# A change to a kernel

A Trainium2 kernel in raw Bass. Each change is traced through the code before it is run; then its result is given, and at the end why.

## The inputs

From the reference program:

~~~python
D_MODEL = 2048
BATCH = 1
SEQ = 256
DEPTH = 2
N_MIXERS = 2
PLE_DIM = 256
CONV_K = 31
FFN_CONV_K = 3
D_FF = 5632
DIFF_HEAD_DIM = 128
DIFF_HEADS = D_MODEL // (2 * DIFF_HEAD_DIM)
Q_BLOCK = 128
N_CONV_LAYERS = (DEPTH + 1) // 2
N_ATTN_LAYERS = DEPTH // 2
RMS_EPS = 1e-6
LN_EPS = 1e-5
MASK_VALUE = -1e30
kernel_name = "hybrid_conformer_conv_diff_attn_convffn"
_drawn_inputs = setup_inputs
def setup_inputs(seed: int = 0) -> dict:
    key = jax.random.key(seed)
    ks = jax.random.split(key, 32)
    D, F, dh = D_MODEL, D_FF, DIFF_HEAD_DIM
    na, nb = N_CONV_LAYERS, N_ATTN_LAYERS
    nrm = lambda k, shape, s: jax.random.normal(k, shape, jnp.float32) * s
    gain = lambda k, shape: 1.0 + 0.05 * jax.random.normal(k, shape, jnp.float32)
    return {
        "x": nrm(ks[0], (BATCH, SEQ, D), 1.0),
        "p": nrm(ks[1], (DEPTH, BATCH, SEQ, PLE_DIM), 1.0),
        "pre_mix_g": gain(ks[2], (DEPTH, D)),
        "post_mix_g": gain(ks[3], (DEPTH, D)),
        "conv_w_pw1": nrm(ks[4], (na, D, 2 * D), D ** -0.5),
        "conv_b_pw1": nrm(ks[5], (na, 2 * D), 0.02),
        "conv_w_dw": nrm(ks[6], (na, CONV_K, D), CONV_K ** -0.5),
        "conv_b_dw": nrm(ks[7], (na, D), 0.02),
        "conv_ln_g": gain(ks[8], (na, D)),
        "conv_ln_b": nrm(ks[9], (na, D), 0.02),
        "conv_w_pw2": nrm(ks[10], (na, D, D), D ** -0.5),
        "conv_b_pw2": nrm(ks[11], (na, D), 0.02),
        "attn_w_qkv": nrm(ks[12], (nb, D, 3 * D), D ** -0.5),
        "attn_lambda_q1": nrm(ks[13], (nb, dh), 0.1),
        "attn_lambda_k1": nrm(ks[14], (nb, dh), 0.1),
        "attn_lambda_q2": nrm(ks[15], (nb, dh), 0.1),
        "attn_lambda_k2": nrm(ks[16], (nb, dh), 0.1),
        "attn_subln_g": gain(ks[17], (nb, 2 * dh)),
        "attn_w_o": nrm(ks[18], (nb, D, D), D ** -0.5),
        "pre_ffn_g": gain(ks[19], (DEPTH, D)),
        "post_ffn_g": gain(ks[20], (DEPTH, D)),
        "ffn_w_in": nrm(ks[21], (DEPTH, D, 2 * F), D ** -0.5),
        "ffn_w_dw": nrm(ks[22], (DEPTH, FFN_CONV_K, 2 * F), FFN_CONV_K ** -0.5),
        "ffn_w_out": nrm(ks[23], (DEPTH, F, D), F ** -0.5),
        "ple_pre_g": gain(ks[24], (DEPTH, D)),
        "ple_w_gate": nrm(ks[25], (DEPTH, D, D), D ** -0.5),
        "ple_b_gate": nrm(ks[26], (DEPTH, D), 0.02),
        "ple_w_proj": nrm(ks[27], (DEPTH, PLE_DIM, D), PLE_DIM ** -0.5),
        "ple_post_g": gain(ks[28], (DEPTH, D)),
    }
def setup_inputs(seed=0):
    import zlib
    import numpy as np
    out = dict(_drawn_inputs(seed))
    spreads = {}
    factors = {'attn_lambda_q1': 64.0,
     'attn_lambda_k1': 54.752,
     'attn_subln_g': 2.691,
     'ple_pre_g': 4.48,
     'ple_b_gate': 24.143,
     'attn_lambda_q2': 6.281,
     'attn_lambda_k2': 6.853}
    for name, (base, spread) in spreads.items():
        noise = np.random.default_rng([zlib.crc32(name.encode()), seed]).standard_normal(out[name].shape)
        drawn = base * np.exp(spread * noise) if base else spread * noise
        out[name] = __import__('jax').numpy.asarray(drawn.astype(out[name].dtype))
    for name, factor in factors.items():
        out[name] = (out[name] * factor).astype(out[name].dtype)
    return out
~~~

## The kernel

This version passes the check below. Parts that the changes do not touch are left out, as marked.

~~~python
import math
from contextlib import ExitStack
import concourse.bass as bass
from concourse import mybir
F32 = mybir.dt.float32
F32R = mybir.dt.float32r
ALU = mybir.AluOpType
ACT = mybir.ActivationFunctionType
AX_X = mybir.AxisListType.X
P = 128
RING = 4
UNIT_KT = 2
UNIT_N = 512
PAIR_N = UNIT_N // 2
# ... lines 15 to 19 left out
        self.sem, self.n, self.loop = sem, 0, None
# ... lines 21 to 25 left out
    def enter(self, i, per):
        self.loop = (i, per, self.n)
    def leave(self, count):
        _, per, start = self.loop
        assert self.n - start == per, (self.n - start, per)
        self.n, self.loop = start + per * count, None
def plus(i, per, k):
    return k if i is None else i * per + k
def trunk(nc, t, out):
    D = t["x"].shape[2]
    T = t["x"].shape[1]
    FF = t["ffn_w_out"].shape[1]
    DEPTH = t["p"].shape[0]
    PLE = t["p"].shape[3]
    CK = t["conv_w_dw"].shape[1]
    FK = t["ffn_w_dw"].shape[1]
    DH = t["attn_lambda_q1"].shape[1]
    HEADS = D // (2 * DH)
    KT = D // P
    FT = FF // P
    HALVES = T // P
    NC = D // UNIT_N
    UPC = KT // UNIT_KT
    FUPC = FT // UNIT_KT
    PIECES = NC * HALVES
    assert (DH, HALVES, FK, PLE, UPC, FUPC, DEPTH) == (P, 2, 3, 2 * P, 8, 22, 2)
    LAMBDA_INIT = 0.8 - 0.6 * math.exp(-0.3 * 1)
    SCALE = DH ** -0.5
# ... lines 54 to 60 stand in the diff
    SLOT_OF = (6, 10, 7, 11, 0, 4, 8, 1, 2, 3, 5, 9)
    EARLY = (2, 2)
    place, UNITS = {}, 0
# ... lines 64 to 67 left out
        place[name] = UNITS
# ... lines 69 to 75 left out
    sets_before = {"up0": 0, "qk": CH_FFN, "up1": CH_FFN + CH_QK}
    ADD = {"mix0": 0, "ffn0": 1, "ple0": 2, "mix1": 3, "ffn1": 4, "ple1": 5}
    LEFT = {"ln": 0, "ffn0": 1, "ple0": 2, "mix1": 3, "attn": 4, "ffn1": 5, "ple1": 6}
    HNORM = {"mix0": 0, "ffn0": 1, "ple0": 2, "mix1": 3, "ffn1": 4, "ple1": 5}
    ON_PE = (0, 2, 1)
    ON_DVE = (4, 6, 3, 5, 7)
    BLOCKS, PV_LAG = HEADS * HALVES, 6
    STEPS = BLOCKS + 2
    V_START = 2
    BPC = BLOCKS // NC
    V_POS = [V_START + a * (NC * UPC - 2 - V_START) // (STEPS - 1) for a in range(STEPS)]
    V_NEW = [b - a for a, b in zip([0] + V_POS, V_POS)]
    V_COPY = {next(a for a in range(STEPS) if V_POS[a] >= UPC * (c + 1)): c for c in range(NC - 1)}
    arena = -(-nc.sbuf_base // 32) * 32
# ... lines 90 to 103 left out
    ident = sb("ident", [P, P])
    ones = sb("ones", [P, P])
    p_rows = sb("p_rows", [P, HALVES, PLE])
    p_x = sb("p_x", [P, PLE // P, 2, T], F32R)
# ... lines 108 to 111 left out
    rstd = sb("rstd", [P, HALVES])
# ... lines 113 to 132 left out
    for layer in range(DEPTH):
# ... lines 134 to 144 left out
    def tenant(at, name, shape, dt=F32):
        assert at % 32 == 0
        return nc.alloc_sbuf_tensor_at(name, shape, dt, offset=at)
# ... lines 148 to 171 left out
    y_kept = tenant(x_at + nbytes([P, KT, T]), "y_kept", [P, PIECES, UNIT_N])
    x32 = tenant(x_at, "x32", [P, KT, T])
# ... lines 174 to 180 stand in the diff
    z_early = tenant(arena + 16 * SLOT, "z_early", [P, HALVES, EARLY[1] * UNIT_N])
    sig = tenant(arena + 9 * SLOT, "sig", [P, HALVES, UNIT_N])
    bias = tenant(arena + 14 * SLOT, "bias", [P, D])
    qk = tenant(arena, "qk", [P, HEADS, 4, T])
# ... lines 185 to 194 left out
    with ctx:
        def sem(name):
            return ctx.enter_context(nc.semaphore(name))
        ps = ctx.enter_context(nc.psum_tensor("ps", [P, 8, UNIT_N], F32))
        tiles = ps[:].rearrange("p b (k t) -> p (b k) t", t=T)
# ... lines 200 to 203 left out
        units_used = sem("units_used")
        set_free = sem("set_free")
        consts_landed = {name: sem(f"consts_landed_{name}") for name in ("first", "second", "pool")}
# ... lines 207 to 219 left out
        turned = sem("turned")
        x_hi = sem("x_hi")
        x_ready = sem("x_ready")
# ... lines 223 to 227 left out
        h_updated = sem("h_updated")
# ... lines 229 to 263 left out
        mid_ready = sem("mid_ready")
# ... lines 265 to 271 stand in the diff
        early_ready = sem("early_ready")
# ... lines 273 to 276 left out
        v_ready = sem("v_ready")
# ... lines 278 to 282 left out
        w_t_ready = sem("w_t_ready")
        pv_done = sem("pv_done")
        o_copied = sem("o_copied")
# ... lines 286 to 289 left out
        out_stored = sem("out_stored")
# ... lines 291 to 298 stand in the diff
            return u + RING
# ... lines 300 to 342 left out
            def token_stage(name, w, units, chunks_per_loop=1):
                wv = w.rearrange("(k p) n -> p k n", p=P)
                with sp.Fori(0, w.shape[1] // (UNIT_N * chunks_per_loop)) as i:
                    for n in range(chunks_per_loop * units):
                        cc, j = divmod(n, units)
                        u = place[name] + n
                        columns = bass.ds(i * (chunks_per_loop * UNIT_N) + cc * UNIT_N, UNIT_N)
                        load(i, chunks_per_loop * units, u,
                             [(raw[:, u % RING, q], wv[:, UNIT_KT * j + q, columns]) for q in range(UNIT_KT)])
# ... lines 352 to 430 left out
        def _(pool):
# ... lines 432 to 460 left out
            pool.wait_ge(early_ready, EARLY[0])
            pool.dma_start(z_saved[0][:], z_early[:]).then_inc(early_stored, 16)
            power(rstd[:], meansq[:], HALVES)
            for layer in range(DEPTH):
                if layer == 1:
                    pool.wait_ge(early_ready, EARLY[0] + EARLY[1])
                    pool.dma_start(z_saved[1][:], z_early[:]).then_inc(early_stored, 16)
# ... lines 468 to 474 stand in the diff
                    nc.gpsimd.affine_select(out=mask[:, P:T], in_=mask[:, P:T], compare_op=ALU.is_ge, fill=MASK, base=0,
# ... lines 476 to 500 left out
        def _(act):
            act.sem_inc(stats_done, 1)
            act.sem_inc(hstats_done, 1)
            def split(i, per, first, n):
                for u in range(first, first + n):
                    act.wait_ge(landed[u % RING], plus(i, 32 * per // RING, 32 * (u // RING + 1)))
                    act.wait_ge(units_used, plus(i, per, slot_free(u)))
                    nc.scalar.copy(w_hi[:, u % RING], raw[:, u % RING]).then_inc(hi_split, 1)
            def chunk(i, per, first, post, tail=0, done=0):
                n = UPC - max(tail, 1)
                split(i, per, first + RING + done, n - done)
                post()
                split(i, per, first + RING + n, UPC - tail - n)
            def col(name, k=0):
                return cols[:, bass.ds(k + col_at[name], 1)]
            def h_squares(norm, add=None, pieces=range(PIECES)):
                for n in pieces:
                    c, half, columns = piece(n)
                    if add is None:
                        act.wait_ge(x_landed[c], 32)
                    else:
                        act.wait_ge(h_updated, PIECES * ADD[add] + n + 1)
                    act.wait_ge(hstats_done, PIECES * HNORM[norm] + n + 1)
                    nc.scalar.activation(h_sink[:], h[:, half, columns], ACT.Square,
# ... lines 525 to 532 stand in the diff
                    made(half)
# ... lines 534 to 551 stand in the diff
                split(None, 0, first + 4, 1)
                x_high(left, scale, range(8, KT))
# ... lines 554 to 558 left out
            def keep_rstd(n, bank=6):
                act.wait_ge(spread, n)
                nc.scalar.copy(rstd_all[:], ps[:, bank, 0:T]).then_inc(rstd_all_ready, 1)
            def keep_columns(some):
                for g in some:
# ... lines 564 to 566 left out
                    bank, at = column_bank(g)
# ... lines 568 to 647 left out
            def token_stage(name, add, biases=False, done=0):
                def post(i, c):
                    end = place[name] + UPC * (c + 1 if i is None else 1 + peeled)
                    def made(half):
                        if biases:
                            act.wait_ge(biased, c * HALVES + (half + 1))
                        else:
                            wait_chunk(act, name, c, half, plus(i, UPC, used(end)))
                    y_squares(c * HALVES + PIECES * ADD[add], lambda half: ps[:, c * HALVES + half], c, made)
                peeled = int(done > 0)
                if done:
# ... lines 659 to 676 stand in the diff
# ... lines 677 to 681 left out
                        act.wait_ge(units_used, plus(i, per, used(first + UPC)))
                        nc.scalar.copy(qk[:, c], ps[:, 4 * s:4 * s + 4, T:2 * T]).then_inc(low_copied, 1)
# ... lines 684 to 720 left out
                    head_gain = lambda kt: lam[:, 6 + kt % 2:7 + kt % 2]
                    for a in range(STEPS):
# ... lines 723 to 727 left out
                        if a < BLOCKS:
                            exponentials(a)
# ... lines 730 to 745 stand in the diff
# ... lines 746 to 749 left out
                def up_chunk(i, c, s):
                    per, first = 2 * UPC, place[f"up{layer}"] + UPC * s
                    def ahead(k):
                        split(i, per, first + UPC + RING + k, 1)
                    split(i, per, first + 2 * RING, RING)
                    act.wait_ge(units_used, plus(i, per, used(first + UPC)))
# ... lines 756 to 759 left out
                    for f in range(4):
                        ins = nc.scalar.activation(acc[:, f], ext[:, f, 0:T], ACT.Copy,
                                                   scale=col(f"ffn_tap{layer}0", c * 2 + (f if f < 2 else FT + f - 2)))
# ... lines 763 to 802 left out
                    def post():
                        sigmoid(c)
                        squares(c)
# ... lines 806 to 813 left out
                if last:
# ... lines 815 to 818 left out
                    for k, n in enumerate(ON_PE):
                        _, half, columns = piece(n)
# ... lines 821 to 823 left out
                        act.dma_start(out[0].rearrange("(h p) n -> p h n", p=P)[:, half, columns],
                                      h[:, half, columns]).then_inc(out_stored, 16)
        @block.vector
        def _(dve):
            dve.sem_inc(split_done, RING)
            dve.sem_inc(set_free, 2)
# ... lines 830 to 832 left out
            def split(i, per, first, n):
                for u in range(first, first + n):
                    dve.wait_ge(hi_split, plus(i, per, u + 1))
# ... lines 836 to 846 stand in the diff
# ... lines 847 to 849 left out
# ... lines 850 to 857 stand in the diff
                for half in range(HALVES):
                    dve.wait_ge(stats_done, k + (half + 2))
                    if last and half == HALVES - 1:
                        inverse_root(stat, D)
                    part = piece_of(half)
                    if kept is None:
                        step.mark(nc.vector.tensor_tensor(part, part, gain[:, bass.ds(c * UNIT_N, UNIT_N)], ALU.mult))
                    else:
                        nc.vector.tensor_tensor(kept(half), part, gain[:, bass.ds(c * UNIT_N, UNIT_N)], ALU.mult).then_inc(moved, 1)
            def residual(source, pieces):
                for n in pieces:
# ... lines 869 to 886 stand in the diff
                dve.wait_ge(rstd_ready, stats[0])
                residual(source, range(PIECES // 2))
                x_low(left, scale, range(0, 4))
                split(None, 0, first + 1, 1)
# ... lines 891 to 901 stand in the diff
                dve.wait_ge(rstd_ready, stats[0])
            def diagonals(source):
                for half in range(HALVES):
                    nc.vector.tensor_scalar(diag[:, half], ident[:], source(half), None, ALU.mult).then_inc(diag_ready, 1)
# ... lines 906 to 908 left out
            def add_bias(c, made, product, dst, scale=None):
                for half in range(HALVES):
                    made(half)
                    rows = bias[:, bass.ds(c * UNIT_N, UNIT_N)]
                    if scale is None:
                        ins = nc.vector.tensor_tensor(dst(half), product(half), rows, ALU.add)
# ... lines 915 to 922 stand in the diff
                if kt % 2 == 0:
                    dve.wait_ge(x_turned, kt // 2 + 1)
                nc.vector.tensor_scalar(x32[:, kt], tiles[:, KT // 2 + kt % (KT // 2)], col("pre_mix_g", kt), None,
                                        ALU.mult).then_inc(x32_ready, 1)
            dve.wait_ge(hstats_done, PIECES * (HNORM["mix0"] + 1) + 1)
# ... lines 928 to 1061 left out
            split(None, 0, RING + 1, 1)
# ... lines 1063 to 1069 stand in the diff
                def post(i, c):
                    bank = lambda half: ps[:, c * HALVES + half]
# ... lines 1072 to 1094 stand in the diff
                        split(i, per, first + 2 * RING, RING)
                        if i is None and c == 0:
                            dve.wait_ge(rstd_all_ready, 3)
                        dve.wait_ge(low_copied, c + (sets_before["qk"] + 1))
# ... lines 1099 to 1102 left out
                        nc.vector.tensor_tensor(qk[:, c], qk[:, c], rstd_tiles, ALU.mult).then_inc(set_free, 1)
# ... lines 1104 to 1155 left out
                    def head_norm(c):
                        dve.wait_ge(rstd_ready, stats[0])
                        dve.wait_ge(o_copied, BPC * (c + 1))
                        for half in range(HALVES):
                            part = hn[:, half, UNIT_N * c:UNIT_N * (c + 1)].rearrange("p (a e) -> p a e", e=2 * DH)
                            nc.vector.tensor_tensor(part, part, orstd[:, 2 * c:2 * c + 2, half].unsqueeze(2).to_broadcast([P, 2, 2 * DH]),
                                                    ALU.mult).then_inc(hn_ready, 1)
                    head_gain = lambda kt: lam[:, 6 + kt % 2:7 + kt % 2]
                    dve.wait_ge(early_stored, 32)
                    for a in range(STEPS):
# ... lines 1166 to 1172 left out
                        c, k = divmod(a - PV_LAG - 1, BPC)
                        if c >= 1 and k == 0:
# ... lines 1175 to 1187 stand in the diff
                    x_low("attn", head_gain, range(8, 12))
# ... lines 1189 to 1196 stand in the diff
                    dve.wait_ge(p_hi, layer + 1)
                    nc.vector.tensor_tensor(p_x[:, :, 1], tiles[:, 14:16], p_x[:, :, 0].bitcast(F32),
# ... lines 1199 to 1202 left out
                def up_chunk(i, c, s):
                    per, first = 2 * UPC, place[f"up{layer}"] + UPC * s
                    number = c + (layer * CH_FFN + 1)
                    def ahead(k):
                        split(i, per, first + UPC + RING + k, 1)
# ... lines 1208 to 1320 left out
        def _(pe):
            pe.sem_inc(units_used, RING)
            mm = nc.tensor.matmul
            def turn(n_before, chunks):
                for c in chunks:
                    pe.wait_ge(hn_ready, n_before + HALVES * (c + 1))
                    for half in range(HALVES):
# ... lines 1328 to 1335 stand in the diff
                        kt += 4 * c
                        if n == 0:
                            pe.wait_ge(h_updated, PIECES * ADD[add] + HALVES * c + 1)
                        if n == 2:
                            pe.wait_ge(h_updated, PIECES * ADD[add] + HALVES * (c + 1))
                        ins = nc.tensor.transpose(tiles[:, turned_at(left, kt), P * half:P * (half + 1)], h[:, half, P * kt:P * (kt + 1)], ident[:])
                    ins.then_inc(turned, HALVES)
            def spread_statistic(bank, n):
                pe.wait_ge(diag_ready, 2 * n)
                for half in range(HALVES):
# ... lines 1346 to 1357 stand in the diff
                            ins = mm(ps[:, 4 * s + f, 0:T], w_lo[:, u % RING, q, columns], x[:, kt, 0],
# ... lines 1359 to 1374 stand in the diff
                feature_chunk(None, 0, name, 0, 0, left, 0, between)
# ... lines 1376 to 1379 left out
            def half_unit(u, bank, kts, operand, start, stop, half):
                for q, kt in enumerate(kts):
                    hi, lo = (operand[:, kt, a, P * half:P * (half + 1)] for a in range(2))
                    first, last = start and q == 0, stop and q == UNIT_KT - 1
# ... lines 1384 to 1390 left out
            def token_unit(u, bank, kts, operand, start, stop, between=lambda: None):
                half_unit(u, bank, kts, operand, start, stop, 0)
                between()
                half_unit(u, bank, kts, operand, start, stop, 1)
            def token_chunk(i, first, bank, left=None, between=lambda j: None, start_with=4):
                for j in range(UPC):
                    u = first + j
                    if left is not None:
                        pe.wait_ge(x_ready, KT * LEFT[left] + max(2 * j + 2, start_with))
                    pe.wait_ge(split_done, plus(i, UPC, is_split(u)))
                    token_unit(u, bank, (2 * j, 2 * j + 1), x, j == 0, j == UPC - 1)
                    between(j)
            def token_stage(name, left, start_with=4):
                with pe.Fori(0, NC) as i:
                    token_chunk(i, place[name], lambda half: ps[:, i * HALVES + half], left, start_with=start_with)
# ... lines 1406 to 1433 left out
            def keep_warm(n, bank):
                for _ in range(n):
                    mm(ps[:, bank, 0:P], ident[:], ident[:], start=True, stop=True)
# ... lines 1437 to 1517 left out
            def project_early(c, half):
                for k in range(PLE // P):
                    ins = mm(ps[:, 5 - 2 * c + half], p_32[:, k, P * half:P * (half + 1)], w_early[:, c, k],
                             start=k == 0, stop=k == PLE // P - 1)
                return ins
            pe.wait_ge(early_loaded, 16 * EARLY[0])
# ... lines 1524 to 1527 left out
            project_early(1, 1).then_inc(early_made, 1)
            token_chunk(None, place["pw2"], lambda half: ps[:, half], "ln", start_with=2)
            pe.wait_ge(early_ready, EARLY[0])
            with pe.Fori(0, NC - 1) as i:
                token_chunk(i, place["pw2"] + UPC, lambda half: ps[:, (i + 1) * HALVES + half])
            for layer in range(DEPTH):
                if layer == 1:
# ... lines 1535 to 1547 stand in the diff
                            pe.wait_ge(rstd_all_ready, 3)
                    feature_stage("qk", "mix1", CH_QK, between_qk)
                    def v_units(units):
                        for n in units:
                            c, j = divmod(n, UPC)
                            if j == 0 and c >= 2:
                                pe.wait_ge(v_ready, c - 1)
# ... lines 1555 to 1557 left out
                    def weighted_sum(b, bank):
                        head = b // 2
                        for k in range(b % 2 + 1):
                            ins = mm(ps[:, bank, 0:2 * DH], w_t[:, head, b % 2 + k], v_sb[:, k, 2 * DH * head:2 * DH * (head + 1)],
                                     start=k == 0, stop=k == b % 2)
                        ins.then_inc(pv_done, 1)
                    pe.wait_ge(set_free, sets_before["qk"] + CH_QK + 1)
                    for a in range(STEPS):
# ... lines 1566 to 1576 left out
                        if a >= 2:
                            d = a - 2
                            pe.wait_ge(wts_ready, d + 1)
                            if d:
                                pe.wait_ge(w_t_ready, d)
# ... lines 1582 to 1584 left out
                        if a >= PV_LAG:
                            d = a - PV_LAG
                            pe.wait_ge(v_ready, d // BPC + 1)
                            pe.wait_ge(w_t_ready, d + 1)
# ... lines 1589 to 1603 stand in the diff
                        if j == 3:
                            turn(0, range(3, 4))
# ... lines 1606 to 1614 stand in the diff
                        for half in range(HALVES):
                            ins = nc.tensor.transpose(tiles[:, 14 + k, P * half:P * (half + 1)],
# ... lines 1617 to 1627 stand in the diff
                        pe.wait_ge(rstd_all_ready, (2, 4)[layer])
                feature_stage(f"up{layer}", f"ffn{layer}", CH_FFN, embedding_rows)
# ... lines 1630 to 1637 left out
                def project(c, between=lambda: None):
                    u = place[f"proj{layer}"] + c - EARLY[layer]
                    pe.wait_ge(split_done, is_split(u))
                    pe.wait_ge(y_moved, PIECES * layer + 2 * (c % 2) + 2)
                    token_unit(u, lambda half: ps[:, 2 * (c % 2) + half], (0, 1), p_x, True, True, between)
                project(2)
# ... lines 1644 to 1657 stand in the diff
                with pe.Fori(0, NC - 1 - last) as i:
                    token_chunk(i, place[f"gates{layer}"], lambda half: ps[:, (i + 1) * HALVES + half])
            first = place[f"gates{DEPTH - 1}"] + UPC * (NC - 2)
            bank = lambda half: ps[:, (NC - 1) * HALVES + half]
# ... lines 1662 to 1664 left out
            for half in range(HALVES):
                for j in range(UPC - RING, UPC):
                    pe.wait_ge(split_done, is_split(first + j))
                    half_unit(first + j, bank, (2 * j, 2 * j + 1), x, False, j == UPC - 1, half)
# ... lines 1669 to 1676 stand in the diff
        "conv_ln_b", "conv_w_pw2", "conv_b_pw2", "attn_w_qkv", "attn_lambda_q1", "attn_lambda_k1",
# ... lines 1678 to 1693 left out
~~~

## The check

Each version is built for the chip and then run in the instruction-level simulator with its race detector on. The run must end, and the outputs must be finite and agree with the reference within bounds. A version can fail by a data race, a semaphore race, a deadlock, NaN or inf, wrong values, a read of memory that it has not written, or a refusal by the build. The simulator fills memory that was never written with NaN and refuses most reads of bytes that still belong to an earlier tile.

## Change 1, to the kernel above

~~~diff
--- before.py
+++ after.py
@@ -54,7 +54,8 @@
     CH_GLU, CH_FFN, CH_QK = D // PAIR_N, FF // PAIR_N, D // PAIR_N
     ACT_PAIRS = 5
     PE_TAPS = 14
-    WARM_UP, WARM, MIX_WARM, END_WARM = 6, 5, (17, 13), 10
+    WARM_UP, MIX_WARM = 6, (15, 13)
+    QUICK = {"mix0": 0, "ple0": 1, "mix1": 2}
     GRING = 12
     PAIRS = 2 * CH_GLU
     SUMMED = PAIRS - 2
@@ -174,7 +175,7 @@
     xn = tenant(x_at + nbytes([P, KT, T]), "xn", [P, KT, T])
     tap_diag = tenant(x_at, "tap_diag", [P, PE_TAPS, P])
     wg = tenant(raw_at, "wg", [P, GRING, UNIT_KT, UNIT_N])
-    y_first = tenant(arena, "y_first", [P, HALVES, UNIT_N])
+    y_mix = tenant(arena, "y_mix", [P, PIECES, UNIT_N])
     z = tenant(arena, "z", [P, HALVES, D])
     p_32 = tenant(arena + 5 * SLOT - nbytes([P, PLE // P, T]), "p_32", [P, PLE // P, T])
     w_early = tenant(x_at + 4 * nbytes([P, 2, T]), "w_early", [P, EARLY[0], UNIT_KT, UNIT_N])
@@ -265,7 +266,8 @@
         biased = sem("biased")
         proj_ready = sem("proj_ready")
         y_moved = sem("y_moved")
-        first_moved = sem("first_moved")
+        mix_moved = sem("mix_moved")
+        h_begun = sem("h_begun")
         early_loaded = sem("early_loaded")
         p_copied = sem("p_copied")
         early_made = sem("early_made")
@@ -291,8 +293,8 @@
         sums_made = sem("sums_made")
         sums_kept = sem("sums_kept")
         def turned_at(left, kt):
-            homes = {"ple0": (12, 8, 12, 4), "ple1": (12, 8, 12, 4)}.get(left)
-            return kt if homes is None else homes[kt // 4] + kt % 4
+            homes = {"attn": (0, 4, 8, 12), "ple0": (12, 8, 12, 4), "ple1": (12, 8, 12, 4)}.get(left, (12, 8, 12, 8))
+            return homes[kt // 4] + kt % 4
         def projected(layer, c):
             return sum(NC - EARLY[n] for n in range(layer)) + c - EARLY[layer]
         def used(u):
@@ -468,7 +470,7 @@
                     power(rstd[:], meansq[:], HALVES)
                     for k, n in enumerate(("q1", "k1", "q2", "k2")):
                         pool.dma_start(lam_rows[:, k], t[f"attn_lambda_{n}"][0].partition_broadcast(P)).then_inc(lam_landed, 16)
-                    pool.wait_ge(h_updated, PIECES * (ADD["ple0"] + 1))
+                    pool.wait_ge(set_free, sets_before["qk"] + 2 + 3)
                     load_gain(t["post_mix_g"][1])
                     nc.gpsimd.memset(mask[:], 0.0).then_inc(pool_consts, 1)
                     pool.wait_ge(pool_consts, 7)
@@ -525,8 +527,8 @@
                                          accum_out=hstat[:, half, c:c + 1]).then_inc(hstats_done, 1)
             def x_high(left, scale, kts=range(KT)):
                 for kt in kts:
-                    if kt % 4 == 0:
-                        act.wait_ge(turned, PIECES * (LEFT[left] - 1) + kt // 2 + 2)
+                    if kt % 2 == 0:
+                        act.wait_ge(turned, PIECES * (LEFT[left] - 1) + kt // 2 + 1)
                     nc.scalar.activation(x[:, kt, 0], tiles[:, turned_at(left, kt)], ACT.Copy, scale=scale(kt)).then_inc(x_hi, 1)
             def y_squares(k, source, c, made, halves=range(HALVES)):
                 for half in halves:
@@ -534,18 +536,30 @@
                     act.wait_ge(stats_done, k + (half + 1))
                     nc.scalar.activation(y_sink[:], source(half), ACT.Square,
                                          accum_out=stat[:, half, bass.ds(c, 1)]).then_inc(stats_done, 1)
-            def new_h(add, left, scale, first):
-                x_high(left, scale, range(KT // 2))
-                h_squares(left, add, range(PIECES // 2))
-                x_high(left, scale, range(KT // 2, KT))
-                split(None, 0, first + RING, 2)
-                h_squares(left, add, range(PIECES // 2, PIECES))
-                split(None, 0, first + RING + 2, 2)
+            def new_h_quick(add, left, scale, first, cast):
+                def ahead(k):
+                    if k >= cast:
+                        split(None, 0, first + k, 1)
+                x_high(left, scale, range(0, 4))
+                ahead(2)
+                h_squares(left, add, range(0, 3))
+                x_high(left, scale, range(4, 8))
+                ahead(3)
+                h_squares(left, add, range(3, 4))
+                ahead(4)
+                h_squares(left, add, range(4, 6))
+                x_high(left, scale, range(8, 12))
+                ahead(5)
+                h_squares(left, add, range(6, 7))
+                x_high(left, scale, range(12, KT))
+                ahead(6)
+                h_squares(left, add, range(7, PIECES))
+                ahead(7)
             def new_h_behind(add, left, scale, first, project):
                 project(0)
                 split(None, 0, first + 2, 1)
+                x_high(left, scale, range(0, 4))
                 project(1)
-                x_high(left, scale, range(0, 4))
                 split(None, 0, first + 3, 1)
                 x_high(left, scale, range(4, 8))
                 h_squares(left, add, range(0, 4))
@@ -659,18 +673,21 @@
                     chunk(None, 0, place[name], lambda: post(None, 0), done=done)
                 with act.Fori(0, NC - peeled) as i:
                     chunk(i, UPC, place[name] + UPC * peeled, lambda: post(i, i + 1 if peeled else i))
+            split(None, 0, place["pw2"] + RING + 2, 2)
             act.wait_ge(early_made, 1)
             for c in range(EARLY[0]):
                 b = 5 - 2 * c
                 nc.scalar.copy(z_early[:, :, UNIT_N * c:UNIT_N * (c + 1)], ps[:, b:b + 2]).then_inc(early_ready, 1)
-            token_stage("pw2", "mix0", biases=True, done=2)
+            token_stage("pw2", "mix0", biases=True, done=4)
             for layer in range(DEPTH):
                 if layer == 1:
                     def project_early(c):
                         act.wait_ge(units_used, used(place["early1"] + c + 1))
                         nc.scalar.copy(z_early[:, :, UNIT_N * c:UNIT_N * (c + 1)],
-                                       ps[:, 4 + 2 * c:6 + 2 * c]).then_inc(early_ready, 1)
-                    new_h_behind("ple0", "mix1", lambda kt: col("pre_mix_g", KT + kt), place["qk"], project_early)
+                                       ps[:, 2 * c:2 * c + 2]).then_inc(early_ready, 1)
+                    for c in range(EARLY[1]):
+                        project_early(c)
+                    new_h_quick("ple0", "mix1", lambda kt: col("pre_mix_g", KT + kt), place["qk"], 2)
                     def qk_chunk(i, c, s, last):
                         per, first = 2 * UPC, place["qk"] + UPC * (c if i is None else 2 + s)
                         if i is None and c == 0:
@@ -730,16 +747,17 @@
                         if a > PV_LAG:
                             o_squares(a - PV_LAG - 1)
                     o_squares(BLOCKS - BPC - 1)
-                    split(None, 0, place["v"] + RING + V_POS[-1], NC * UPC - V_POS[-1])
+                    x_high("attn", head_gain, range(0, 4))
+                    split(None, 0, place["v"] + RING + V_POS[-1], 1)
                     copy_v(NC - 1)
-                    x_high("attn", head_gain, range(0, 4))
+                    split(None, 0, place["v"] + RING + V_POS[-1] + 1, 1)
                     for b in range(BLOCKS - BPC, BLOCKS):
                         o_squares(b)
                     x_high("attn", head_gain, range(4, 12))
                     split(None, 0, place["wo"] + RING, 2)
                     x_high("attn", head_gain, range(12, KT))
                     token_stage("wo", "mix1", done=2)
-                new_h(f"mix{layer}", f"ffn{layer}", lambda kt: col("pre_ffn_g", layer * KT + kt), place[f"up{layer}"])
+                new_h_quick(f"mix{layer}", f"ffn{layer}", lambda kt: col("pre_ffn_g", layer * KT + kt), place[f"up{layer}"], RING)
                 def p_high(layer):
                     act.wait_ge(p_turned, layer + 1)
                     nc.scalar.copy(p_x[:, :, 0], tiles[:, 14:16]).then_inc(p_hi, 1)
@@ -836,11 +854,11 @@
                     dve.wait_ge(units_used, plus(i, per, slot_free(u)))
                     nc.vector.tensor_tensor(w_lo[:, u % RING], raw[:, u % RING], w_hi[:, u % RING].bitcast(F32),
                                             ALU.subtract).then_inc(split_done, 1)
-            def chunk(i, first, post, last=False, done=0):
-                split(i, UPC, first + RING + done, UPC - 1 - done)
+            def chunk(i, first, post, last=False, done=0, behind=1):
+                split(i, UPC, first + RING + done, UPC - behind - done)
                 post()
                 if not last:
-                    split(i, UPC, first + RING + UPC - 1, 1)
+                    split(i, UPC, first + RING + UPC - behind, behind)
             def col(name, k=0):
                 return cols[:, bass.ds(k + col_at[name], 1)]
             def inverse_root(partial, count):
@@ -850,8 +868,7 @@
                 nc.vector.tensor_scalar(meansq[:], ssum[:], 1.0 / count, RMS_EPS, ALU.mult, ALU.add).then_inc(var_ready, 1)
             def x_low(left, scale, kts=range(KT)):
                 for kt in kts:
-                    if kt % 2 == 0:
-                        dve.wait_ge(x_hi, KT * LEFT[left] + kt + 2)
+                    dve.wait_ge(x_hi, KT * LEFT[left] + kt + 1)
                     nc.vector.scalar_tensor_tensor(x[:, kt, 1], tiles[:, turned_at(left, kt)], scale(kt), x[:, kt, 0].bitcast(F32),
                                                    ALU.mult, ALU.subtract).then_inc(x_ready, 1)
             def times_gain(k, c, piece_of, last=False, kept=None, moved=y_moved):
@@ -869,18 +886,37 @@
                     c, half, columns = piece(n)
                     nc.vector.scalar_tensor_tensor(h[:, half, columns], source(c, half), rstd[:, half:half + 1],
                                                    h[:, half, columns], ALU.mult, ALU.add).then_inc(h_updated, 1)
-            def new_h(source, left, scale, first):
+            def residual_begun(source):
+                for q in range(UNIT_N // PAIR_N):
+                    columns = slice(PAIR_N * q, PAIR_N * (q + 1))
+                    for half in range(HALVES):
+                        nc.vector.scalar_tensor_tensor(h[:, half, columns], source(0, half)[:, columns], rstd[:, half:half + 1],
+                                                       h[:, half, columns], ALU.mult, ALU.add).then_inc(h_updated if q else h_begun, 1)
+            def new_h_quick(source, left, scale, first, done):
+                def ahead(k):
+                    if k >= done:
+                        split(None, 0, first + k, 1)
                 dve.wait_ge(dve_step, step.value())
                 dve.wait_ge(rstd_ready, stats[0])
-                residual(source, range(PIECES // 2))
-                x_low(left, scale, range(KT // 2))
-                split(None, 0, first + RING - 1, 1)
-                residual(source, range(PIECES // 2, PIECES))
-                x_low(left, scale, range(KT // 2, KT))
-                split(None, 0, first + RING, 2)
+                residual_begun(source)
+                x_low(left, scale, range(0, 2))
+                residual(source, range(2, 3))
+                x_low(left, scale, range(2, 4))
+                ahead(1)
+                residual(source, range(3, 4))
+                ahead(2)
+                x_low(left, scale, range(4, 8))
+                ahead(3)
+                residual(source, range(4, 6))
+                ahead(4)
+                residual(source, range(6, PIECES))
+                x_low(left, scale, range(8, 12))
+                ahead(5)
+                x_low(left, scale, range(12, KT))
+                ahead(6)
                 dve.wait_ge(hstats_done, PIECES * (HNORM[left] + 1) + 1)
                 inverse_root(hstat, D)
-                split(None, 0, first + RING + 2, 2)
+                ahead(7)
                 dve.wait_ge(rstd_ready, stats[0])
             def new_h_behind(source, left, scale, first):
                 dve.wait_ge(dve_step, step.value())
@@ -891,11 +927,11 @@
                 x_low(left, scale, range(4, 8))
                 split(None, 0, first + 2, 1)
                 residual(source, range(PIECES // 2, PIECES))
-                split(None, 0, first + 3, 1)
+                split(None, 0, first + 3, 2)
                 x_low(left, scale, range(8, 12))
-                split(None, 0, first + 4, 1)
+                split(None, 0, first + 5, 1)
                 x_low(left, scale, range(12, KT))
-                split(None, 0, first + 5, 2)
+                split(None, 0, first + 6, 1)
                 dve.wait_ge(hstats_done, PIECES * (HNORM[left] + 1) + 1)
                 inverse_root(hstat, D)
                 split(None, 0, first + 7, 1)
@@ -915,8 +951,8 @@
                     else:
                         ins = nc.vector.scalar_tensor_tensor(dst(half), product(half), scale(half), rows, ALU.mult, ALU.add)
                     ins.then_inc(biased, 1)
-            def first_kept(c, half):
-                return ps[:, 2 * c + half] if c else y_first[:, half]
+            def mix_kept(c, half):
+                return y_mix[:, c * HALVES + half]
             nc.vector.memset(u_ext[:, :, 0:PAD], 0.0).then_inc(pads_clear, 1)
             dve.wait_ge(cols_ready, 1)
             for kt in range(KT):
@@ -1063,7 +1099,7 @@
             low_of(7)
             dve.wait_ge(p_hi, 1)
             nc.vector.tensor_tensor(p_x[:, :, 1], p_32[:], p_x[:, :, 0].bitcast(F32), ALU.subtract).then_inc(p_ready, 1)
-            def token_stage(name, add, biases=False, done=0):
+            def token_stage(name, add, biases=False, done=0, behind=1):
                 dve.wait_ge(gain_landed, 16 * (ADD[add] + 1))
                 if biases:
                     dve.wait_ge(bias_landed, 16)
@@ -1072,23 +1108,19 @@
                     if biases:
                         end = place[name] + UPC * (1 + int(done > 0) if i is not None else c + 1)
                         add_bias(c, lambda half: wait_chunk(dve, name, c, half, plus(i, UPC, used(end))), bank, bank)
-                    if i is None and c == 0:
-                        times_gain(PIECES * ADD[add], 0, bank, kept=lambda half: y_first[:, half], moved=first_moved)
-                    else:
-                        times_gain(c * HALVES + PIECES * ADD[add], c, bank, i is None and c == NC - 1)
+                    times_gain(c * HALVES + PIECES * ADD[add], c, bank, i is None and c == NC - 1,
+                               lambda half: y_mix[:, bass.ds(c * HALVES + half, 1)].rearrange("p a n -> p (a n)"), mix_moved)
                 if done:
                     chunk(None, place[name], lambda: post(None, 0), done=done)
                 peeled = int(done > 0)
                 with dve.Fori(0, NC - 1 - peeled) as i:
-                    step.enter(i, HALVES)
                     chunk(i, place[name] + UPC * peeled, lambda: post(i, i + 1 if peeled else i))
-                    step.leave(NC - 1 - peeled)
-                chunk(None, place[name] + UPC * (NC - 1), lambda: post(None, NC - 1), True)
-            token_stage("pw2", "mix0", biases=True, done=2)
+                chunk(None, place[name] + UPC * (NC - 1), lambda: post(None, NC - 1), True, behind=behind)
+            token_stage("pw2", "mix0", biases=True, done=2, behind=2)
             z_pieces = lambda c, half: z[:, half, UNIT_N * c:UNIT_N * (c + 1)]
             for layer in range(DEPTH):
                 if layer == 1:
-                    new_h_behind(z_pieces, "mix1", lambda kt: col("pre_mix_g", KT + kt), place["qk"])
+                    new_h_quick(z_pieces, "mix1", lambda kt: col("pre_mix_g", KT + kt), place["qk"], 1)
                     rstd_diagonals()
                     def qk_chunk(i, c, s, last):
                         per, first = 2 * UPC, place["qk"] + UPC * (c if i is None else 2 + s)
@@ -1175,13 +1207,15 @@
                             head_means(c - 1)
                         if c >= 1 and k == 1:
                             head_norm(c - 1)
+                    assert NC * UPC - V_POS[-1] == 2
                     copy_o(BLOCKS - BPC - 1)
+                    x_low("attn", head_gain, range(0, 4))
                     head_means(NC - 2)
-                    split(None, 0, place["v"] + RING + V_POS[-1], NC * UPC - V_POS[-1])
+                    split(None, 0, place["v"] + RING + V_POS[-1], 1)
                     head_norm(NC - 2)
                     for b in range(BLOCKS - BPC, BLOCKS):
                         copy_o(b)
-                    x_low("attn", head_gain, range(0, 4))
+                    split(None, 0, place["v"] + RING + V_POS[-1] + 1, 1)
                     head_means(NC - 1)
                     x_low("attn", head_gain, range(4, 8))
                     head_norm(NC - 1)
@@ -1189,8 +1223,8 @@
                     split(None, 0, place["wo"] + RING, 2)
                     x_low("attn", head_gain, range(12, KT))
                     token_stage("wo", "mix1", done=2)
-                dve.wait_ge(first_moved, HALVES * (layer + 1))
-                new_h(first_kept, f"ffn{layer}", lambda kt: col("pre_ffn_g", layer * KT + kt), place[f"up{layer}"])
+                dve.wait_ge(mix_moved, PIECES * (layer + 1))
+                new_h_quick(mix_kept, f"ffn{layer}", lambda kt: col("pre_ffn_g", layer * KT + kt), place[f"up{layer}"], 2 + layer)
                 rstd_diagonals()
                 nc.vector.memset(ext[:, :, 0:FK - 1], 0.0).then_inc(pads_clear, 1)
                 def p_low(layer):
@@ -1328,8 +1362,21 @@
                         for kt in range(4 * c, 4 * c + 4):
                             ins = nc.tensor.transpose(tiles[:, kt, P * half:P * (half + 1)], hn[:, half, P * kt:P * (kt + 1)], ident[:])
                     ins.then_inc(turned, HALVES)
+            TURNS = {0: range(1, 2), 2: range(2, 3), 3: range(3, 4)}
+            BECOMES = {"mix0": "ffn0", "ffn0": "ple0", "ple0": "mix1", "mix1": "ffn1", "ffn1": "ple1"}
+            def turn_begun(add):
+                for q in range(UNIT_N // PAIR_N):
+                    for half in range(HALVES):
+                        if q:
+                            pe.wait_ge(h_updated, PIECES * ADD[add] + half + 1)
+                        else:
+                            pe.wait_ge(h_begun, HALVES * QUICK[add] + half + 1)
+                        for kt in (2 * q, 2 * q + 1):
+                            ins = nc.tensor.transpose(tiles[:, turned_at(BECOMES[add], kt), P * half:P * (half + 1)],
+                                                      h[:, half, P * kt:P * (kt + 1)], ident[:])
+                    ins.then_inc(turned, 1)
             def turn_h(add, chunks):
-                left = {"ffn0": "ple0", "ffn1": "ple1"}.get(add)
+                left = BECOMES[add]
                 for c in chunks:
                     for n in range(4 * HALVES):
                         half, kt = (0, n) if n < 4 else (1, n - 4)
@@ -1346,12 +1393,12 @@
                     ins = mm(ps[:, bank, P * half:P * (half + 1)], ones[:], diag[:, half], start=True, stop=True)
                 ins.then_inc(spread, 1)
             def feature_chunk(i, per, name, s, c, left, n, between=None):
-                def product(j, blocks):
+                def product(j):
                     u = place[name] + n * UPC + j
                     pe.wait_ge(split_done, plus(i, per, is_split(u)))
                     for q in range(UNIT_KT):
                         kt = UNIT_KT * j + q
-                        for f in blocks:
+                        for f in range(4):
                             columns = slice(P * f, P * (f + 1))
                             mm(ps[:, 4 * s + f], w_hi[:, u % RING, q, columns], x[:, kt].rearrange("p a t -> p (a t)"),
                                start=kt == 0, stop=False)
@@ -1359,16 +1406,10 @@
                                      start=False, stop=kt == KT - 1)
                     return ins
                 pe.wait_ge(set_free, c + (sets_before[name] + 1))
-                early = 0
-                if i is None and n == 0:
-                    early = 2
-                    pe.wait_ge(x_ready, KT * LEFT[left] + 4)
-                    for j in range(early):
-                        product(j, (0, 1))
                 for j in range(UPC):
                     if i is None and n == 0:
-                        pe.wait_ge(x_ready, KT * LEFT[left] + max(2 * j + 2, KT // 2))
-                    product(j, (2, 3) if j < early else (0, 1, 2, 3)).then_inc(units_used, 1)
+                        pe.wait_ge(x_ready, KT * LEFT[left] + 2 * j + 2)
+                    product(j).then_inc(units_used, 1)
                     if between is not None:
                         between(j)
             def feature_stage(name, left, chunks, between):
@@ -1535,13 +1576,14 @@
                     for c in range(EARLY[1]):
                         u = place["early1"] + c
                         pe.wait_ge(split_done, is_split(u))
-                        pe.wait_ge(biased, 2 * PIECES - 2 * (EARLY[1] - 1 - c))
-                        token_unit(u, lambda half: ps[:, 4 + 2 * c + half], (0, 1), p_x, True, True)
-                    turn_h("ple0", range(NC // 2))
+                        pe.wait_ge(biased, PIECES + 2 * (c + 1))
+                        token_unit(u, lambda half: ps[:, 2 * c + half], (0, 1), p_x, True, True)
+                    pe.wait_ge(biased, 2 * PIECES)
+                    turn_begun("ple0")
+                    pe.wait_ge(early_ready, EARLY[0] + EARLY[1])
                     def between_qk(j):
-                        if j == 2:
-                            pe.wait_ge(early_ready, EARLY[0] + EARLY[1])
-                            turn_h("ple0", range(NC // 2, NC))
+                        if j in TURNS:
+                            turn_h("ple0", TURNS[j])
                         if j == 6:
                             spread_statistic(6, 4)
                         if j == UPC - 1:
@@ -1589,15 +1631,17 @@
                             if d:
                                 pe.wait_ge(o_copied, d)
                             weighted_sum(d, 7)
+                    pe.wait_ge(v_ready, NC - 1)
+                    turn(0, range(0, 1))
                     v_units(range(V_POS[-1], NC * UPC))
-                    turn(0, range(0, 1))
-                    pe.wait_ge(v_ready, NC)
-                    pe.wait_ge(w_t_ready, BLOCKS)
-                    pe.wait_ge(o_copied, BLOCKS - BPC)
-                    for b in range(BLOCKS - BPC, BLOCKS):
-                        weighted_sum(b, 7 - b % BPC)
-                    turn(0, range(1, 2))
                     def rest_of_o(j):
+                        if j == 0:
+                            pe.wait_ge(v_ready, NC)
+                            pe.wait_ge(w_t_ready, BLOCKS)
+                            pe.wait_ge(o_copied, BLOCKS - BPC)
+                            for b in range(BLOCKS - BPC, BLOCKS):
+                                weighted_sum(b, 7 - b % BPC)
+                            turn(0, range(1, 2))
                         if j == 1:
                             pe.wait_ge(o_copied, BLOCKS)
                             turn(0, range(2, 3))
@@ -1606,9 +1650,10 @@
                     token_chunk(None, place["wo"], lambda half: ps[:, half], "attn", rest_of_o)
                     with pe.Fori(0, NC - 1) as i:
                         token_chunk(i, place["wo"] + UPC, lambda half: ps[:, (i + 1) * HALVES + half])
-                pe.wait_ge(first_moved, HALVES * (layer + 1))
+                pe.wait_ge(mix_moved, PIECES * layer + HALVES)
                 keep_warm(MIX_WARM[layer], 0)
-                turn_h(f"mix{layer}", range(NC // 2))
+                pe.wait_ge(mix_moved, PIECES * (layer + 1))
+                turn_begun(f"mix{layer}")
                 def turn_p(layer):
                     pe.wait_ge(p_landed, 16 * (layer + 1))
                     for k in range(PLE // P):
@@ -1617,11 +1662,10 @@
                                                       p_rows[:, half, P * k:P * (k + 1)], ident[:])
                     ins.then_inc(p_turned, 1)
                 def embedding_rows(j):
-                    if j == 1:
-                        turn_h(f"mix{layer}", range(NC // 2, NC))
-                    if j == 4:
+                    if j in TURNS:
+                        turn_h(f"mix{layer}", TURNS[j])
+                    if j == 5:
                         turn_p(layer)
-                    if j == 5:
                         spread_statistic(6, (3, 5)[layer])
                     if j == UPC - 1:
                         pe.wait_ge(p_ready, 2 + 2 * layer)
@@ -1644,14 +1688,13 @@
                 project(3, lambda: turn_h(f"ffn{layer}", range(1)))
                 turn_h(f"ffn{layer}", range(1, NC // 2))
                 pe.wait_ge(proj_ready, projected(layer, 3))
-                keep_warm(WARM, 0)
                 def rest_of_h(j):
                     if j == 2:
                         pe.wait_ge(proj_ready, projected(layer, NC))
                         turn_h(f"ffn{layer}", range(NC // 2, NC))
                     if j == 5 and layer == 0:
                         turn_p(1)
-                token_chunk(None, place[f"gate{layer}"], lambda half: ps[:, half], f"ple{layer}", rest_of_h)
+                token_chunk(None, place[f"gate{layer}"], lambda half: ps[:, half], f"ple{layer}", rest_of_h, start_with=2)
                 if layer == 0:
                     pe.wait_ge(p_ready, 3)
                 last = int(layer + 1 == DEPTH)
@@ -1669,8 +1712,6 @@
             for k, n in enumerate(ON_PE):
                 _, half, columns = piece(n)
                 mm(ps[:, k], ident[:], h[:, half, columns], start=True, stop=False)
-                if half == 1:
-                    keep_warm(END_WARM, len(ON_PE))
                 pe.wait_ge(diag_ready, 11 + half)
                 mm(ps[:, k], diag[:, half], z[:, half, columns], start=False, stop=True).then_inc(sums_made, 1)
 _INS = ["x", "p", "pre_mix_g", "post_mix_g", "conv_w_pw1", "conv_b_pw1", "conv_w_dw", "conv_b_dw", "conv_ln_g",
~~~

### Trace

1. The hunks, in order.
- Constants: `WARM`, `END_WARM` go; `QUICK` indexes `h_begun`.
- `y_first` (2 pieces) becomes `y_mix` (8 pieces) at `arena`, where `z` and `qk` also start.
- Semaphores `mix_moved`, `h_begun` replace `first_moved`.
- `turned_at`: default homes (12, 8, 12, 8), so tiles 12-15 (banks 6, 7) and 8-11 (banks 4, 5), each used twice.
- Pool: the load of `post_mix_g[1]` waits on `set_free`, no longer on `h_updated`.
- ACT: `x_high` waits per pair of kt; `new_h_quick`; `project_early` reads banks 0-3; attention tail reordered; two more splits before pw2.
- DVE: `x_low` waits per kt; `residual_begun`, `new_h_quick`; every `times_gain` writes `y_mix`; attention tail reordered.
- PE: `turn_begun`, `TURNS`; early products dropped; early1 into banks 0-3; `weighted_sum` tail moved into `rest_of_o(0)`; `turn_p` moved to j == 5; two `keep_warm` calls go.

2. Counts on `turned`, `h_updated`, `h_begun`. `turn_begun` adds 1 twice, after kt 0,1 and after kt 2,3: 2 for chunk 0, the same as `turn_h`. `x_high` at kt 0 wants base+1, at kt 2 base+2, at kt 4 base+3, at kt 6 base+4. For chunks where `turn_h` adds 2 at once, base+3 and base+4 are met by one increment. `residual_begun` gives `h_begun` 2 at q=0 and `h_updated` 2 at q=1, so 8 per add are kept. `QUICK` order mix0, ple0, mix1 gives waits 1,2, then 3,4, then 5,6, matching the DVE calls. The counts agree.

3. Reuse of tiles in `new_h_quick` for ffn0 (x_ready base B). `turn_begun` writes tiles 12-13 (bank 6) at q=0 and 14-15 (bank 7) at q=1, so ACT reading bank 6 meets PE writing bank 7 only. After `product(0)`, chunk 1 goes to tiles 8-11. After `product(2)`, which waited `x_ready >= B+6`, chunk 2 overwrites 12-15, whose readers kt 0-3 are done. After `product(3)`, waiting B+8, chunk 3 overwrites 8-11, read by kt 4-7. At j == 5, `x_ready >= B+12` covers kt 8-11, so `turn_p` into tiles 14:16 and `spread_statistic(6)` find banks 6, 7 free. The `x_ready` wait in `feature_chunk` closes each reuse.

4. The first write of tiles 12-15. For the mixes, `pe.wait_ge(mix_moved, PIECES * (layer + 1))` follows every DVE read of banks 0-7, and `times_gain` waited `stats_done` for ACT's squares. For ple0, `pe.wait_ge(biased, 2 * PIECES)` stands before `turn_begun`. Early1 into banks 0-3 waits `biased >= 10` and `12`; `early_ready >= 4` precedes qk set 0 writing banks 0-3. The gate-stage readers on ACT (`sigmoid`, `squares`) are left out.

5. Does `x_low` per kt put ACT and DVE on one bank together? Tiles 12 and 13 share bank 6 (`t=T`, 256 columns each). Before, `dve.wait_ge(x_hi, KT * LEFT[left] + kt + 2)` at even kt held DVE until ACT had read both tiles of the bank. Now DVE's kt 0 waits `x_hi >= base+1` only. ACT's `x_high` for kt 1 has no wait (`kt % 2 == 0` only) and follows kt 0 directly, reading tile 13 in bank 6 while DVE reads tile 12 in bank 6, all 128 partitions. The Trainium skill, "PSUM — Partial Sum Buffer", states that any two engines on one bank and quadrant collide, reads against reads included, even at disjoint columns. No semaphore orders DVE's kt 0 read against ACT's kt 1 read: ACT never waits on `x_ready` there. The pair is unordered on every schedule, at every even kt of every `x_low` call. The first is at "ln" if that uses `x_low` (lines left out), and at the latest the printed ffn0 `new_h_quick`.

6. Deadlock in `new_h_quick`? First = place of up0. ACT with cast 4 splits units +4..+7. `ahead(4)` needs the slot of unit +0 (product 0), which needs `x_ready >= B+2`, given by DVE early. DVE with done 2: pw2's last chunk with `behind=2` splits 6 units from first+4, reaching up0+1, so `ahead(2)`, `ahead(3)` continue. ACT's loop already split through up0+3. DVE `x_low(4..7)` needs ACT `x_high(4..7)`, needing turn 1 (after product 0; `h_updated` base+3, base+4 given before). ACT's `h_squares(0..2)` needs base+3, from `residual(2)`, after `x_low(0,1)`. `ahead(5)` on ACT needs product 1, done before turn 2. Layer 1: `behind=1` reaches up1+2, done 3. For qk: done 1, cast 2; `ahead(2)` on ACT follows `x_high(0..3)`. No cycle appears.

7. ACT pw2: `split(RING+2, 2)` now stands before `early_made`, with done 4 leaving 7-4 = 3 units, then 1. Units +6, +7 need pw2 units +2, +3 used. PE prints `project_early(1, 1).then_inc(early_made, 1)` before the first chunk, and waits `early_ready` only after it. Chunk 0 needs `split_done` for +6, +7, which these give. It runs through.

8. Attention tail. PE: `v_ready >= 3`, `turn(0)` into tiles 0-3 (banks 0, 1), then the last 2 v units (V_POS[-1] = 2 + 28 = 30, 32-30 = 2, the assert holds). wo chunk 0 writes banks 0, 1 after `x_ready >= base+4`. ACT splits wo+2 (place v + 34) then `copy_v(3)`, which needs both v units; slot of wo+2 is v30. wo+3 needs v31. DVE `copy_o(12..15)` needs the sums in `rest_of_o(0)`, after wo unit 0, split earlier. wo unit 3 is split after these. `turn(0, range(1, 2))` writes banks 2, 3, after `v_ready >= NC`. The banks of the v chunks and the wait inside `copy_v` are left out.

9. `y_mix` is 16 KiB per partition at `arena`, the size of `z` at the same address. `p_32` ends at `5 * SLOT`; SLOT is left out, so overlap with `p_32` or earlier tenants cannot be formed. `mix_moved >= 8` orders DVE's writes before `residual`. In layer 1 `y_mix` overwrites `qk`, whose reader lines are left out; wo chunk 0 ends after the scores on PE.

10. Pool gain load: `set_free >= CH_FFN + 5` comes from DVE's qk multiply of chunk 2, after all ple0 residuals, later than the old wait. `set_free` may have more than one incrementer over the kernel; the printed qk one is DVE alone.

11. The removed `keep_warm` calls carry no waits. The removed early products take only `x_ready >= +4`, replaced by per-j waits.

12. Weighing. Counts, reuse and deadlock checks close on printed lines. The fault found is step 5: the pairwise wait that kept ACT and DVE off one bank is gone, leaving unordered reads of bank 6 by two engines. It is certain on every schedule and ranks above the unseen overlaps of step 9. A PSUM bank conflict, reported as a data race, is forecast, with the doubt that the detector may let read against read pass.

Verdict before the run: it fails with a data race (chance of passing: 30 in 100).

### Result

The version failed with a data race.

~~~text
PsumBankConflict: PSUM bank conflict (core 0): DVE READ(ps) and the earlier Activation READ(ps) both use PSUM bank 6, partitions 0-31, and nothing orders them: the earlier instruction is Activation instruction #289 and engine DVE is only synchronized with Activation instructions through #288.
Prior Instruction I-3184 : ACT Activation out=[dt.float32r@x_50_set+512:[[8192, 128], [1, 256]]] in=[dt.float32@ps_set+3328:[[4096, 128], [1, 256]], 0, dt.float32@cols_72_set+115:[[706, 128], [1, 1]], 0] func=ActivationFunctionType.Copy  update:S[x_hi]++1
Current Instruction I-6631 : DVE TensorScalarPtr wait:S[x_hi]>=17 out=[dt.float32r@x_50_set+256:[[8192, 128], [1, 256]]] in=[dt.float32@ps_set+3072:[[4096, 128], [1, 256]], dt.float32@cols_72_set+114:[[706, 128], [1, 1]], dt.float32@x_50_set:[[8192, 128], [1, 256]]] op0=AluOpType.mult reverse0=False op1=AluOpType.subtract reverse1=False apply_transpose=False is_tensor_scalar_addr=False is_scalar_tensor_tensor=True is_tensor_tensor_scan=False negate_second_output=False  update:S[x_ready]++1
~~~

## Trying a fix

Step 5 found this fault. `x_hi>=17` is ffn0's kt 0: DVE reads offset 3072 (tile 12), while Activation #289 reads offset 3328 (tile 13), both bank 6. A repair must make DVE wait for both of the pair's `x_hi` counts; `x_low` serves every caller.

~~~diff
--- before.py
+++ after.py
@@ -869,5 +869,6 @@
             def x_low(left, scale, kts=range(KT)):
                 for kt in kts:
-                    dve.wait_ge(x_hi, KT * LEFT[left] + kt + 1)
+                    if kt % 2 == 0:
+                        dve.wait_ge(x_hi, KT * LEFT[left] + kt + 2)
                     nc.vector.scalar_tensor_tensor(x[:, kt, 1], tiles[:, turned_at(left, kt)], scale(kt), x[:, kt, 0].bitcast(F32),
                                                    ALU.mult, ALU.subtract).then_inc(x_ready, 1)
~~~

At each even kt DVE now waits until ACT has read both tiles of the bank, and every printed `x_low` range starts even. The ACT reads of kt 0 and 1 need only the first `turned` increment, which needs `h_begun`, given before `x_low`, so no cycle arises. The risk is a second fault behind the first, in the attention tail or where `y_mix` shares bytes with unseen tenants. Passing is likelier. Chance of passing: 77 in 100.

The patched version passed the check.

The run confirms the cause, and that no second fault lay behind it in the simulator; the patched version was not run on a chip. The patch cures the fault and gives up the per-kt release of DVE. "A repair must" is too strong: an ACT wait, before it reads the odd kt, for DVE's read of the even kt would order these two reads as well. "need only the first `turned` increment, which needs `h_begun`" holds for `new_h_quick` alone: "attn" rests on `hn_ready`, the `turn_h` stages on `h_updated`.

## Why change 1 failed

The rule comes from the Trainium skill, "PSUM — Partial Sum Buffer": two engines on one bank and quadrant collide, read against read and at disjoint columns too. The kernel before the change also kept two kt per bank, protected by `kt + 2` at even kt.

A chip would be harmed whenever the two reads overlap: that page reports status 1004 and mostly wrong read data. The waits allow the overlap, since DVE may read kt 0 while ACT reads kt 1; the failing version was not run on a chip.

The trace in hindsight. Step 5 decided it, with the right cause, bank and pair. The result settles two doubts: the detector refuses read against read, and the first conflict it reports is at "ffn0", not "ln". The step's "at every even kt of every `x_low` call" is too wide: in `new_h_behind`, DVE's split of unit +5 comes before kt 12 to 15, and ACT's matching split likely stands after `x_high(left, scale, range(8, KT))`, in left-out lines.

Step 1, "every `times_gain` writes `y_mix`", is false: only the call in `token_stage` does; `moved=y_moved` stays the default. Step 11, "take only `x_ready >= +4`", is false: `product` also waits on `split_done`, which the remaining calls repeat. Step 7's "which these give" is inexact: ACT's splits raise `hi_split`, and DVE's splits, which wait for it, raise `split_done`.

Steps 6, 7 and 8 rested on left-out lines (`place` order, `slot_free`); steps 4 and 9 left points open. The patched version keeps `y_mix` at `arena`, so the simulator finds no overlap fault there.

To carry over. When a wait between two engines that use PSUM is changed, map each access to its 2 KiB bank and 32-partition quadrants, and check that any two accesses by different engines to one bank and quadrant are still ordered; reads collide with reads.
